# A change to a kernel

A Trainium2 kernel in raw Bass. Each change is traced through the code before it is run; then its result is given, and at the end why.

## The inputs

From the reference program:

~~~python
D_MODEL = 1024
BATCH = 1
SEQ = 256
DEPTH = 2
CHUNK = 64
Q_BLOCK = 128
HEAD_DIM = 64
A_HEADS = 4
B_HEADS = 8
C_HEADS = 8
IDX_HEADS = 4
IDX_DIM = 64
TOPK_MAX = 256
N_BRANCHES = 3
D_FF = 4 * D_MODEL
PLE_DIM = 256
ROPE_THETA = 10000.0
EPS = 1e-6
A_QK = A_HEADS * 2 * HEAD_DIM
A_V = A_HEADS * 2 * HEAD_DIM
A_WIDTH = A_V
B_WIDTH = B_HEADS * HEAD_DIM
C_WIDTH = C_HEADS * HEAD_DIM
IN_SPLITS = (A_QK, A_QK, A_V, B_WIDTH, B_WIDTH, B_WIDTH, C_WIDTH, C_WIDTH, C_WIDTH,
             IDX_HEADS * IDX_DIM, IDX_DIM, IDX_HEADS, N_BRANCHES * D_MODEL)
W_IN_COLS = (2 * A_QK + A_V + 3 * B_WIDTH + 3 * C_WIDTH + IDX_HEADS * IDX_DIM + IDX_DIM
             + IDX_HEADS + N_BRANCHES * D_MODEL)
RET_HEADS = 4
RET_DK = 128
RET_DV = 256
RET_QK = RET_HEADS * RET_DK
RET_V = RET_HEADS * RET_DV
ROPE_BASE = 10000.0
HG_HEADS = 8
HG_DK = 128
HG_DV = 128
HG_K = HG_HEADS * HG_DK
HG_V = HG_HEADS * HG_DV
HG_BLOCK = 16
SWA_HQ = 16
SWA_HKV = 4
SWA_HD = 64
SWA_WINDOW = 128
def setup_inputs(seed=0):
    out = dict(first_inputs(seed))
    for name, value in second_inputs(seed + 1).items():
        if name != "x":
            out[name + "_2"] = value
    return out
def setup_inputs(seed=0):
    import zlib
    import numpy as np
    out = dict(_drawn_inputs(seed))
    spreads = {}
    factors = {'c_q_norm': 4.73,
     'c_k_norm': 4.968,
     'ple_norm': 4.416,
     'hgrn_norm_g_2': 24.697,
     'swa_sinks_2': 31.155}
    for name, (base, spread) in spreads.items():
        noise = np.random.default_rng([zlib.crc32(name.encode()), seed]).standard_normal(out[name].shape)
        drawn = base * np.exp(spread * noise) if base else spread * noise
        out[name] = __import__('jax').numpy.asarray(drawn.astype(out[name].dtype))
    for name, factor in factors.items():
        out[name] = (out[name] * factor).astype(out[name].dtype)
    return out
~~~

## The kernel

This version passes the check below. Parts that the changes do not touch are left out, as marked.

~~~python
import math
from contextlib import ExitStack
import numpy as np
import concourse.bass as bass
from concourse import mybir
F32 = mybir.dt.float32
F32R = mybir.dt.float32r
I32 = mybir.dt.int32
ALU = mybir.AluOpType
ACT = mybir.ActivationFunctionType
AX = mybir.AxisListType.X
P = 128
S = 256
T = S // P
D = 1024
KD = D // P
HD = 64
CH = 64
NB = 512
RAW = 4
SPLIT = 3
# ... lines 22 to 27 left out
HG_PAIR = 2 * HG_BLOCK
# ... lines 29 to 31 left out
N_EXPERTS = 8
# ... lines 33 to 37 left out
SCALE = HD ** -0.5
MAGIC = 1.5 * 2.0 ** 23
def shape_constants():
    q, k = np.arange(S), np.arange(S)
    r = np.arange(P)
    parts = {}
    parts["ident"] = np.eye(P)
# ... lines 45 to 47 left out
    parts["chunk_mask"] = by_tile(np.where(chunk_ok, 0.0, NEG))
    by_pair = lambda m: np.concatenate([m[:P, :P], m[P:]], 1)
    parts["chunk_pair"] = by_pair(np.where(chunk_ok, 0.0, NEG))
    parts["window_pair"] = by_pair(np.where(window_ok, 0.0, NEG))
# ... lines 52 to 58 stand in the diff
    late = (r // HG_BLOCK) % 2 == 1
    after_middle = same & late[:, None] & late[None, :] & (r[:, None] <= r[None, :])
    before_middle = same & ~late[:, None] & ~late[None, :] & (r[:, None] > r[None, :])
    parts["from_middle"] = after_middle * 1.0 - before_middle * 1.0
    parts["pair_upto"] = (same & (r[:, None] <= r[None, :])) * 1.0
    parts["pair_later"] = (same & (r[:, None] > r[None, :])) * 1.0
    in_pair = r[:, None] // HG_PAIR == np.arange(P // HG_PAIR)[None, :]
    parts["in_pair"] = np.concatenate([in_pair, in_pair & ~late[:, None]], 1) * 1.0
    half = 64
    inv = (1.0 / (np.float32(10000.0) ** np.linspace(0, 1, half, dtype=np.float32))).astype(np.float32)
    ang = (q.astype(np.float32)[:, None] * inv[None, :]).astype(np.float64)
    parts["ret_cos"] = by_tile(np.cos(ang))
    parts["ret_sin"] = by_tile(np.sin(ang))
    inv1 = np.float32(10000.0) ** (-np.arange(0, HD, 2, dtype=np.float32) / HD)
    parts["inv_freq"] = np.broadcast_to(inv1, (P, HD // 2))
    parts["slots"] = np.broadcast_to(r, (P, P))
    e = np.arange(N_EXPERTS)
    parts["tie_first"] = np.broadcast_to((e[None, :] < e[:, None]).reshape(1, -1) * 1.0, (P, 64))
# ... lines 77 to 80 left out
    return np.concatenate([np.asarray(a, np.float32) for a in parts.values()], 1), at
def parameter_columns(inputs):
    to_columns = lambda x: np.asarray(x).reshape(DEPTH, KD, P).transpose(2, 0, 1).reshape(P, -1)
    to_all = lambda x: np.broadcast_to(np.asarray(x).reshape(1, -1), (P, np.asarray(x).size))
    heads = [np.asarray(inputs[name]) for name in ("a_q_norm", "a_k_norm", "c_q_norm", "c_k_norm", "idx_k_norm")]
    return np.concatenate([to_columns(inputs[name]) for name in ("attn_norm", "mlp_norm", "ple_norm")]
                          + [to_all(np.stack(heads, 1))] + [to_all(inputs[name]) for name in ("a_subln", "swa_sinks_2", "a_lambda")], 1)
def column_tiles(name, layer, rows, c0, n, role="block", block=None):
# ... lines 89 to 128 left out
def product(use, name, of_layer, c0, n, rows=KD, **kw):
    return dict(use=use, tiles=list(column_tiles(name, of_layer, rows, c0, n)), **kw)
def turned(src, dst, chunks=KD, **kw):
    return dict(dict(src=src, dst=dst, cols=[k * P for k in range(chunks)], banks=[4, 5, 6, 7][:chunks // 2],
                     source="ready", waits=[1, 0, 1, 0][:chunks // 2], gain=None, half=False, low={}, after={}), **kw)
def by_tokens(banks=None):
    return turned("X", "HT", tokens=True, banks=banks, waits=[1] * 4)
def given(dst, chunks, first=0):
    return dict(dst=dst, first=first, banks=[7] * chunks, low={}, after={})
def schedule():
    out = []
    ALL = [0, 1, 2, 3]
    def add(kind, **kw):
        out.append(dict(kind=kind, **kw))
# ... lines 143 to 145 left out
    x = turned("X", "HT", gain=("attn_norm", 0), source="x", waits=[0] * 4)
    first = {0: [(x, [0, 1], 0)], 1: [(x, [2, 3], 0)]}
    for l in range(DEPTH):
# ... lines 149 to 164 left out
        ya = turned("P", "YT", 4, waits=[1, 0])
# ... lines 166 to 182 left out
        pt = turned("PLE", "YT", 2, source="ple", waits=[0])
# ... lines 184 to 190 left out
    for l in range(DEPTH):
# ... lines 192 to 221 left out
        if l % 2 == 0:
            add("mlp", use="swiglu", alpha=ALPHA, ln=2 * l + 1, load=2 * l + 2, turned=x, token_begin=x, token_end=2 * l + 2,
                tiles=list(ffn_tiles("ffn_w_gate_2", "ffn_w_up_2", "ffn_w_down_2", l // 2,
                                     [(0, D_FF_2 % NB)] + [(c, NB) for c in range(D_FF_2 % NB, D_FF_2, NB)], True)))
        else:
            tiles = list(ffn_tiles("moe_w_gate_2", "moe_w_up_2", "moe_w_down_2", l // 2,
                                   [(c, NB) for c in range(0, D_EXP, NB)], False))
            add("route", layer=l // 2, ln=2 * l + 1, load=2 * l + 2, turned=x, token_begin=x, expert_tiles=tiles[:SPLIT - 1])
# ... lines 230 to 234 left out
def build(nc, a, out, const_at):
    stages = schedule()
    with ExitStack() as ctx:
        def sb(name, shape, dt=F32):
            return ctx.enter_context(nc.sbuf_tensor(name, [P] + shape, dt))
        def sem(name):
            return ctx.enter_context(nc.semaphore(name))
        raw = sb("weights_raw", [RAW, TILE])
        WH = sb("weights_high", [SPLIT, TILE], F32R)
        WL = sb("weights_low", [SPLIT, TILE], F32R)
        X = sb("x_residual", [T, D])
        HT = [sb(f"h_transposed_{part}", [KD, S], F32R) for part in ("high", "low")]
        YT = [sb(f"y_transposed_{part}", [KD, S], F32R) for part in ("high", "low")]
        RTR = sb("router_high_low", [KD, 2 * N_EXPERTS], F32R)
# ... lines 249 to 254 stand in the diff
        S2 = sb("scratch2", [T, D])
        QKT = sb("qk_transposed", [2, NB])
        PT = sb("weights_transposed", [2, 384])
        n_const = sum(w for _, w in const_at.values())
        at_constants = nc.sbuf_base
        CONST = sb("constants", [n_const])
# ... lines 261 to 265 left out
        PARAM = sb("parameters", [6 * KD + DEPTH * (5 * HD + P + 16)])
        at = [0, 6 * KD, 6 * KD + DEPTH * 5 * HD, 6 * KD + DEPTH * (5 * HD + P), 6 * KD + DEPTH * (5 * HD + P + 16)]
# ... lines 268 to 282 left out
        GCOS = sb("rope_cos_gained", [2, T, 2, HD])
        GSIN = sb("rope_sin_gained", [2, T, 2, HD])
# ... lines 285 to 289 left out
        PS = ctx.enter_context(nc.psum_tensor("banks", [P, 8, NB], F32))
# ... lines 291 to 293 left out
        G = PR[:, :, 2048:3072]
        GS, GB = PR[:, :, 0:1024], PR[:, :, 512:1536]
        PLE = PRf[:, 4992:5504].rearrange("p (t d) -> p t d", t=T)
        buf = dict(X=X, HT=HT, PLE=PLE, YT=YT, P=PR, GB=GB, YH=YH, G=G, GS=GS, MERGED=MERGED, S0=S0, S1=S1, S2=S2)
# ... lines 298 to 303 stand in the diff
        operand = dict(HT=[x.rearrange("p k (t c) -> p k t c", t=T) for x in HT],
                       YT=[x.rearrange("p k (t c) -> p k t c", t=T) for x in YT],
                       YC=[by_chunk(PR_R[:, :, 3072:3584]), by_chunk(PR_R[:, :, 3584:4096])],
                       YS=[by_chunk(PR_R[:, :, 2048:3072]), by_chunk(S1_R[:])])
        def C(name):
# ... lines 309 to 314 stand in the diff
        IDXM = S1f[:, 1536:1920]
        IS, ISW, EQ, GT, EQT = (S2f[:, i * 384:(i + 1) * 384] for i in range(5))
        by_tile = lambda x: (x[:, 0:P], x[:, P:3 * P])
        SQ = sb("square_sums", [T])
# ... lines 319 to 321 left out
        ROUTE = PRf[:, 6464:6592].rearrange("p (t i e) -> p t i e", t=T, i=4)
        ROUTER = PRf[:, 6400:6464].rearrange("p (k e) -> p k e", k=KD)
        RT = PRf[:, 6144:6400].rearrange("p (i t e) -> p i t e", i=2, t=T)
        STATE = S1f[:, 0:1024].rearrange("p (s v) -> p s v", s=8)
        HA = S1f[:, 1024:1536].rearrange("p (b t q) -> p b t q", b=2, t=T)
        QS = S1f[:, 1536:2048].rearrange("p (b q) -> p b q", b=2)
        LAMB = PR[:, 0, 1536:1536 + DEPTH * 4 * HD].rearrange("p (l i d) -> p l i d", l=DEPTH, i=4)
# ... lines 329 to 352 left out
        const_in = sem("constants_loaded")
# ... lines 354 to 364 left out
        turned = sem("bank_turned")
# ... lines 366 to 375 left out
        values_read = sem("values_read")
        token_full = sem("first_token_tile_full")
        dve_to_act = sem("vector_to_scalar")
        act_to_dve = sem("scalar_to_vector")
# ... lines 380 to 385 stand in the diff
        index_read = sem("index_scores_read")
        index_equal = sem("index_equal_ready")
        index_turned = sem("index_equal_turned")
        index_copied = sem("index_equal_copied")
# ... lines 390 to 434 left out
            def add(self, name, k=1):
                self.n[name] = self.n.get(name, 0) + k
                return self.n[name]
        for n, st in enumerate(stages):
# ... lines 439 to 451 left out
            return st["parts"] if "parts" in st else [st] if "tiles" in st else []
        def steps_of(st):
            return [(part, n) for part in st["parts"] for n in range(len(part["tiles"]))]
# ... lines 455 to 483 left out
        for st in stages:
# ... lines 485 to 521 left out
            return buffer[:, slot, 0:tile["rows"] * tile["width"]].rearrange("p (k c) -> p k c", k=tile["rows"])
# ... lines 523 to 530 left out
        for st in stages:
# ... lines 532 to 536 left out
        def _(sp):
            sp.dma_start(X[:], a["x"][0].rearrange("(t p) d -> p t d", p=P)).then_inc(x_in, 16)
            for h, tile in enumerate(static_tiles):
                if h == RAW:
                    sp.dma_start(PARAM[:, 6 * KD:], a["parameters"][:, 6 * KD:at[4]]).then_inc(param_in, 16)
                    sp.dma_start(CONST[:, P:], a["shape_constants"][:, P:]).then_inc(const_in, 16)
                    sp.dma_start(LAMB.rearrange("p l i d -> p (l i d)"), a["parameters"][:, at[4]:]).then_inc(const_in, 16)
                    sp.dma_start(POSI[:], a["positions"]).then_inc(const_in, 16)
# ... lines 545 to 569 left out
        def _(pe):
            c = Count()
            ident = C("ident")
            def tile_products(h, tile, out_of, lhs, first, last, done=0, part=0, parts=1, tokens=None, signal=False):
                if part == 0:
                    pe.wait_ge(low_ready, h + 1 + done)
                high, low = tile_view(WH, h % SPLIT, tile), tile_view(WL, h % SPLIT, tile)
                for k in range(part * tile["rows"] // parts, (part + 1) * tile["rows"] // parts):
                    begin, end = first and k == 0, last and k == tile["rows"] - 1
                    for t in range(len(out_of)) if tokens is None else tokens:
                        nc.tensor.matmul(out_of[t], lhs(0, k, t), high[:, k], start=begin, stop=False)
                        nc.tensor.matmul(out_of[t], lhs(0, k, t), low[:, k], start=False, stop=False)
                        mm = nc.tensor.matmul(out_of[t], lhs(1, k, t), high[:, k], start=False, stop=end)
# ... lines 583 to 618 left out
                            tr = nc.tensor.transpose(PS[:, t["banks"][b], k * P:(k + 1) * P], X[:, b // 2, col:col + P], ident)
# ... lines 620 to 622 left out
                            tr = nc.tensor.transpose(PS[:, t["banks"][b], at:at + P],
                                                     buf[t["src"]][:, i, t["cols"][k]:t["cols"][k] + P], ident)
# ... lines 625 to 632 left out
            def wait_operand(p, tile):
                if "tokens" in p.get("turned", {}):
                    wait_low(p["turned"]["low"][3])
                elif "turned" in p:
                    wait_low(p["turned"]["low"][(p.get("chunk", 0) + tile["k"] + tile["rows"] - 1) // 2])
                if "given" in p:
                    wait_low(p["given"]["low"][tile["k"] + tile["rows"] - 1])
# ... lines 640 to 652 left out
            def begin_by_tokens(x, tiles, run):
                for t in range(T):
                    turn_banks(x, [2 * t, 2 * t + 1])
                    for n, tile in enumerate(tiles):
                        wait_low(x["low"][2 * t + n])
# ... lines 658 to 680 left out
                    first = st["parts"][0]["tiles"][0]
# ... lines 682 to 701 left out
            def pair_scores(bank, same_keys=False):
# ... lines 703 to 705 left out
                for cols, q, keys in ((slice(0, P), 0, P), (slice(P, 3 * P), 1, 2 * P)):
                    for h in range(2):
                        rows = slice(h * HD, (h + 1) * HD)
                        mm = nc.tensor.matmul(PS[:, bank + h, cols], z[rows, q * P:(q + 1) * P], zk[rows, S:S + keys],
                                              start=True, stop=True)
                return mm
            def values_turned(g, n, weights, v0, col):
                wait_low(g["after"][n])
                for kt, cols, at in ((0, slice(0, S), 0), (1, slice(P, S), S)):
                    for h in range(2):
                        mm = nc.tensor.matmul(PS[h * HD:(h + 1) * HD, 7, col + cols.start:col + cols.stop], PR[:, kt, v0[h]:v0[h] + HD],
                                              weights[:, h, at:at + cols.stop - cols.start], start=kt == 0, stop=kt == 1)
                mm.then_inc(turned, 1)
                turned_in[7] = g["low"][n]
# ... lines 720 to 735 left out
            def pairs(st):
# ... lines 737 to 744 left out
                def values_combined(n):
# ... lines 746 to 748 left out
                    for t in range(T):
                        for kt in range(t + 1):
                            mm = nc.tensor.matmul(PS[:, 4, t * P:(t + 1) * P], PT[:, 0, (kt + t) * P:(kt + t + 1) * P],
                                                  PR[:, kt, v0:v0 + P], start=kt == 0, stop=kt == t)
                    mm.then_inc(values_full, 1)
                    c.add("values")
                def turn_scaled(n):
                    pe.wait_ge(probs_scaled, c.add("scaled"))
                    pe.wait_ge(qk_copied, c.of("qk"))
                    wait_low(st["given"]["after"][n])
# ... lines 759 to 800 left out
                else:
                    pair_scores(4).then_inc(scores_full, 1)
                    for n in range(N):
# ... lines 804 to 813 left out
                        values_turned(st["given"], n, PT, pair_cols(use, n)[2], S)
                if use == "C":
# ... lines 816 to 818 left out
                    step(st, *hold[0], inside={2: lambda: (pe.wait_ge(index_roped, c.add("roped")), pe.wait_ge(values_read, c.of("values")), start_turn_qk(4608, 0, 4, keys=KI))})
                    index_scores(0)
                    start_turn_qk(4608 + P, 0, 4, keys=KI)
                    step(st, *hold[1], inside={2: index_scores_and_sticks})
# ... lines 823 to 860 stand in the diff
                    z = qk_turned_in()
                    nc.tensor.matmul(PS[:, 5, 0:S], z[:, S:S + P], z[:, 0:S], start=True, stop=True)
                    nc.tensor.matmul(PS[:, 5, S:S + P], z[:, S + P:2 * S], z[:, P:S], start=True,
                                     stop=True).then_inc(ret_scores, 1)
# ... lines 865 to 867 left out
                for n in range(RET_HEADS):
# ... lines 869 to 876 left out
                    for t in range(T):
                        for kt in range(t + 1):
                            mm = nc.tensor.matmul(PS[:, 6 + n % 2, t * S:(t + 1) * S],
                                                  PT[:, n % 2, (kt + t) * P:(kt + t + 1) * P],
                                                  PR[:, kt, 1024 + n * S:1024 + (n + 1) * S], start=kt == 0, stop=kt == t)
                    mm.then_inc(ret_values, 1)
            def hgrn_scale(st):
                fill = steps_of(st)
                def sums(t):
                    if t:
                        pe.wait_ge(hg_sums_read, c.add("hg_sums"))
                    for bank, which in ((4, FROM_MIDDLE), (6, PAIR_LATER)):
                        for nb in range(2):
                            for half in range(2):
                                mm = nc.tensor.matmul(PS[:, bank + nb, :], which, LOGF[half][:, t, nb * NB:(nb + 1) * NB],
                                                      start=half == 0, stop=half == 1)
                    mm.then_inc(hg_sums, 1)
# ... lines 894 to 900 left out
                for n in range(HG_HEADS):
                    for t in range(T):
                        o = (n * T + t) * 8
                        mm = nc.tensor.matmul(PS[:, 4, o:o + 8], S0[:, t, n * P:(n + 1) * P], C("in_pair"),
                                              start=True, stop=True)
                mm.then_inc(hg_decay_full, 1)
# ... lines 907 to 909 left out
            def hgrn_heads(st):
                blocks = S // HG_PAIR
                per_tile = P // HG_PAIR
                def scores(n):
                    z = qk_turned_in()
                    c.add("hg_scores")
                    for t in range(T):
                        mm = nc.tensor.matmul(PS[:, 7, t * P:(t + 1) * P], z[:, S + t * P:S + (t + 1) * P],
                                              z[:, t * P:(t + 1) * P], start=True, stop=True)
                    mm.then_inc(hg_scores, 1)
                def keys_values(n):
# ... lines 921 to 923 left out
                    for g in range(blocks - 1):
                        t, r = g // per_tile, g % per_tile
                        rows = slice(HG_PAIR * r, HG_PAIR * (r + 1))
                        mm = nc.tensor.matmul(PS[:, 2 + r, t * P:(t + 1) * P], S2[rows, t, n * P:(n + 1) * P],
                                              PR[rows, t, 1024 + n * P:1024 + (n + 1) * P], start=True, stop=True,
                                              tile_position=(rows.start, 0))
                    mm.then_inc(kv_full, 1)
                def output(n):
# ... lines 932 to 940 left out
                    for g in range(1, blocks):
# ... lines 942 to 944 left out
                        mm = nc.tensor.matmul(PS[HG_PAIR * r:HG_PAIR * (r + 1), bank, t * P:(t + 1) * P],
# ... lines 946 to 948 left out
                        mm.then_inc(state_used, 1)
# ... lines 950 to 1030 left out
                    parts = tile["rows"] if any(part for _, _, part in inner) else 1
# ... lines 1032 to 1036 left out
            def route(st):
                for t in range(T):
# ... lines 1039 to 1042 left out
                    for k in range(KD):
                        wait_low(st["turned"]["low"][2 * t + k // 4])
                        for xp in range(2):
                            mm = nc.tensor.matmul(PS[:, t, 0:16], HT[xp][:, k, t * P:(t + 1) * P], RTR[:, k, :],
                                                  start=k == 0 and xp == 0, stop=k == KD - 1 and xp == 1)
                    keep_busy(8 if t == 0 else 0, 2)
                mm.then_inc(pe_to_dve, 1)
                keep_busy(11, 2)
                pe.wait_ge(dve_to_pe, c.add("dve_to_pe"))
                nc.tensor.matmul(PS[:, 1, 0:8], C("strict")[:, 0:P], ROUTE[:, 0, 1, 0:8], start=True, stop=True)
                nc.tensor.matmul(PS[:, 1, 8:16], C("ones"), ROUTE[:, 0, 1, 0:8], start=True, stop=False)
                nc.tensor.matmul(PS[:, 1, 8:16], C("strict")[:, 0:P], ROUTE[:, 1, 1, 0:8], start=False, stop=True)
                nc.tensor.matmul(PS[:, 1, 16:24], C("ones"), ROUTE[:, 0, 1, 0:8], start=True, stop=False)
                nc.tensor.matmul(PS[:, 1, 16:24], C("ones"), ROUTE[:, 1, 1, 0:8], start=False,
                                 stop=True).then_inc(pe_to_dve, 1)
            def experts(st):
                pe.drain().then_inc(choice_turned, 1)
                keep_busy(8, 2)
                def gather(m, kk, bank=5):
# ... lines 1062 to 1065 left out
                    for k in range(4):
                        f = kk * 4 + k
                        for t in range(T):
                            mm = nc.tensor.matmul(PS[:, bank, k * P:(k + 1) * P], X[:, t, f * P:(f + 1) * P],
# ... lines 1070 to 1139 left out
        def _(act):
            c = Count()
            split = [0]
            def high_part(h, tile, done=0):
# ... lines 1144 to 1146 left out
                nc.scalar.activation(tile_view(WH, h % SPLIT, tile), tile_view(raw, h % RAW, tile),
                                     ACT.Copy).then_inc(high_ready, 1)
# ... lines 1149 to 1157 left out
            def setup(st):
                act.dma_start(C("ident"), a["shape_constants"][:, 0:P]).then_inc(ident_in, 16)
# ... lines 1160 to 1162 left out
            def tables():
                act.wait_ge(dve_to_act, c.add("dve_to_act"))
                nc.scalar.activation(COS.rearrange("p t f -> p (t f)"), COS.rearrange("p t f -> p (t f)"), ACT.Sin)
                nc.scalar.activation(SIN.rearrange("p t f -> p (t f)"), SIN.rearrange("p t f -> p (t f)"), ACT.Sin)
                nc.scalar.activation(LAME.rearrange("p l i -> p (l i)"), LAME.rearrange("p l i -> p (l i)"),
                                     ACT.Exp).then_inc(act_to_dve, 1)
# ... lines 1169 to 1182 left out
            def copy_turned(t, banks):
                dst = buf[t["dst"]][0]
                for b in banks:
                    bank = t["banks"][b]
                    act.wait_ge(turned, t["low"][b])
# ... lines 1188 to 1198 left out
            def copy_given(g, n, col):
                act.wait_ge(turned, g["low"][n])
                nc.scalar.activation(operand[g["dst"]][0][:, g["first"] + n], PS[:, 7, col:col + S].rearrange("p (t c) -> p t c", t=T),
                                     ACT.Copy).then_inc(x_high, 1)
# ... lines 1203 to 1210 left out
            def beside(st, step):
                if step == "tables":
                    return tables()
                if step.startswith("qk_squares"):
# ... lines 1215 to 1218 left out
                    nc.scalar.activation(S0[:], PR[:, :, q0:q0 + D], ACT.Square).then_inc(act_to_dve, 1)
                if step.startswith("out_squares"):
                    cols = PR[:, :, 2048:3072]
                    nc.scalar.activation(cols, cols, ACT.Silu).then_inc(act_to_dve, 1)
# ... lines 1223 to 1225 left out
                if step == "bounds2" and st["layer"] > 0:
                    act.wait_ge(dve_to_act, c.add("dve_to_act"))
                    nc.scalar.activation(S2[:, 0], S2[:, 0], ACT.Exp).then_inc(act_to_dve, 1)
# ... lines 1229 to 1231 left out
                if k == 0:
                    act.wait_ge(dve_to_act, c.add("dve_to_act"))
                    act.drain()
                    nc.scalar.activation(hf, hf, ACT.Sigmoid).then_inc(act_to_dve, 1)
                if k == (3 if st["layer"] == 0 else 5):
                    act.wait_ge(dve_to_act, c.add("dve_to_act"))
                    nc.scalar.activation(S0[:], S0[:], ACT.Ln)
                if k == 6:
# ... lines 1240 to 1244 left out
                    nc.scalar.activation(LOGF[0], S0[:], ACT.Copy).then_inc(act_to_dve, 1)
            def ahead(p, n):
                split_to(p["h0"] + n + SPLIT)
# ... lines 1248 to 1280 left out
            def copy_qk(bank, cols=2 * S):
                n = c.add("qk")
                act.wait_ge(qk_turned, n)
                nc.scalar.activation(QKT[:, (n - 1) % 2, 0:cols], PS[:, bank, 0:cols], ACT.Copy).then_inc(qk_copied, 1)
# ... lines 1285 to 1290 left out
            def pairs(st):
# ... lines 1292 to 1303 left out
                for n in range(N):
# ... lines 1305 to 1310 left out
                    if use == "W":
                        nc.scalar.activation(EDS[:], SINKD[:], ACT.Exp)
                    act.drain().then_inc(probs_ready, 1)
                    if use == "A":
                        for p, i in shares[n]:
                            ahead(p, i)
# ... lines 1317 to 1321 left out
                        nc.scalar.activation(PT[:, 0], PS[:, 7, 0:384], ACT.Copy).then_inc(probs_act, 1)
                    else:
                        for p, i in shares[n]:
                            ahead(p, i)
# ... lines 1326 to 1328 left out
                        nc.scalar.activation(PT.rearrange("p h k -> p (h k)"), PS[:, 6:8].rearrange("p b c -> p (b c)")[:, 0:768],
                                             ACT.Copy).then_inc(probs_act, 1)
                    for p, i in shares[n]:
                        take(p, i)
                    if use == "A":
                        act.wait_ge(values_full, c.add("values"))
                        nc.scalar.activation(PR[:, :, n * P:(n + 1) * P], PS[:, 4, 0:S].rearrange("p (t d) -> p t d", t=T),
                                             ACT.Copy).then_inc(values_read, 1)
# ... lines 1337 to 1342 stand in the diff
                    copy_qk(4)
                    ahead(*hold[1])
                    index_relu(1)
                    copy_qk(4)
                    take(*hold[1])
                if use == "C":
                    for p, i in hold:
                        step(st, p, i)
# ... lines 1351 to 1372 stand in the diff
                fill = steps_of(st)
                enter(st)
                if st["layer"] == 0:
                    for l in range(DEPTH):
                        act.dma_start(HGN[:, l], a["hgrn_norm_g_2"][l].partition_broadcast(P)).then_inc(hgn_in, 16)
                copy_qk(4)
                for n in range(RET_HEADS):
                    lg = math.log(1.0 - 2.0 ** (-5.0 - n))
                    nc.scalar.activation(S1f[:, n * 384:(n + 1) * 384], C("dist"), ACT.Exp, scale=lg).then_inc(act_to_dve, 1)
                ahead(*fill[0])
                for n in range(1, RET_HEADS):
                    copy_qk(4)
                    take(*fill[n - 1])
                    ahead(*fill[n])
                take(*fill[RET_HEADS - 1])
            def hgrn_scale(st):
                fill = steps_of(st)
                upto, later = (PS[:, b:b + 2].rearrange("p b c -> p (b c)") for b in (4, 6))
                def exps(t):
                    act.wait_ge(hg_sums, c.add("hg_sums"))
                    if t:
                        act.wait_ge(dve_to_act, c.add("dve_to_act"))
                    nc.scalar.activation(S1[:, 0], upto, ACT.Exp).then_inc(act_to_dve, 1)
                    nc.scalar.activation(S2[:, t], later, ACT.Exp).then_inc(act_to_dve, 1)
                    nc.scalar.activation(S1[:, 1], upto, ACT.Exp, scale=-1.0).then_inc(act_to_dve, 1)
# ... lines 1398 to 1406 left out
                nc.scalar.activation(DEC.rearrange("p n t i r -> p (n t i r)"), PS[:, 4, 0:HG_HEADS * T * 8],
                                     ACT.Exp).then_inc(hg_decay_ready, 1)
# ... lines 1409 to 1411 left out
            def hgrn_heads(st):
                def copy_keys_values(n):
# ... lines 1414 to 1418 left out
                    nc.scalar.activation(KV[:, n % 2, 4:7], PS[:, 2:5, P:2 * P], ACT.Copy).then_inc(kv_copied, 1)
                def take_output(n):
                    act.wait_ge(state_used, c.of("state") + (n + 1) * 7)
                    nc.scalar.activation(YH[:, :, n * P:(n + 1) * P],
                                         PS[:, 6, 0:S].rearrange("p (t d) -> p t d", t=T),
                                         ACT.Copy).then_inc(hg_out_read, 1)
# ... lines 1425 to 1440 left out
            def mlp(st):
# ... lines 1442 to 1446 left out
                for n, tile in enumerate(st["tiles"]):
# ... lines 1448 to 1450 left out
                    if turned_block:
# ... lines 1452 to 1454 left out
                        nc.scalar.activation(HIDT[0][:, tb % 2, 0:k].rearrange("p k s -> p (k s)"),
                                             PS[:, bank:bank + 2].rearrange("p b c -> p (b c)")[:, 0:k * S],
                                             ACT.Copy).then_inc(hid_high, 1)
# ... lines 1458 to 1476 left out
            def route(st):
# ... lines 1478 to 1483 left out
                act.wait_ge(dve_to_act, c.add("dve_to_act"))
                nc.scalar.activation(ROUTE[:, :, 2, 0:8], ROUTE[:, :, 2, 0:8], ACT.Exp).then_inc(act_to_dve, 1)
                high_part(STATIC + 1, st["expert_tiles"][1])
                nc.scalar.activation(MERGED[:], X[:], ACT.Copy, scale=ALPHA).then_inc(act_to_dve, 1)
            def experts(st):
                def gather(m, kk, bank=5):
                    act.wait_ge(gathered, m * 2 + kk + 1)
                    nc.scalar.activation(XG[0][:, 4 * kk:4 * kk + 4].rearrange("p k s -> p (k s)"), PS[:, bank, :],
                                         ACT.Copy).then_inc(gathered_high, 1)
                def copy_choice(m, half, bank=5):
                    act.wait_ge(choice_turned, m + 2)
                    nc.scalar.activation(CHOICET[:, half].rearrange("p t s -> p (t s)"), PS[:, bank, 0:S],
                                         ACT.Copy).then_inc(choice_copied, 1)
# ... lines 1497 to 1501 left out
                with act.Fori(0, passes) as i:
                    for e in range(N_EXPERTS):
                        m = i * N_EXPERTS + e
                        for n, tile in enumerate(st["tiles"]):
# ... lines 1506 to 1512 left out
                            if turned_block:
                                tb = turned_block["block"]
                                act.wait_ge(xh_turned, m * J + tb + 1)
                                nc.scalar.activation(HIDT2[0][:, (e * J + tb) % 2].rearrange("p k s -> p (k s)"),
                                                     PS[:, 4, :], ACT.Copy).then_inc(xh_high, 1)
                            ahead = h + SPLIT - 1
# ... lines 1519 to 1523 left out
                        nc.scalar.activation(YE[0].rearrange("p b c -> p (b c)"), PS[:, 6:8].rearrange("p b c -> p (b c)"),
                                             ACT.Copy).then_inc(down_high, 1)
# ... lines 1526 to 1534 left out
        def _(dve):
# ... lines 1536 to 1538 left out
            def low_part(h, tile, done=0):
                dve.wait_ge(high_ready, h + 1 + done)
                v.tensor_tensor(tile_view(WL, h % SPLIT, tile), tile_view(raw, h % RAW, tile),
                                tile_view(WH, h % SPLIT, tile).bitcast(F32), ALU.subtract).then_inc(low_ready, 1)
# ... lines 1543 to 1639 left out
            def low_turned(t, banks):
                high, low = buf[t["dst"]]
# ... lines 1642 to 1661 left out
            def low_given(g, n, col):
                high, low = (x[:, g["first"] + n] for x in operand[g["dst"]])
# ... lines 1664 to 1684 left out
            def ahead(p, n):
                split_to(p["h0"] + n + SPLIT)
# ... lines 1687 to 1745 left out
                    def add(t):
                        if t == 0:
                            dve.wait_ge(token_full, c.add("token", 2))
                        else:
                            dve.wait_ge(tile_used, p["h0"] + n + 1)
                        i = v.scalar_tensor_tensor(out=X[:, t, cols], in0=X[:, t, cols], scalar=p["alpha"],
                                                   in1=PS[:, 2 * tile["pair"] + t], op0=ALU.mult, op1=ALU.add)
                        if t == 1:
                            i.then_inc(dve_evac, 1)
                        stats(t, 1)
                    layer_norm_first(st["token_end"], add)
            def beside(st, step):
# ... lines 1758 to 1854 left out
                if what == "a_scale":
                    group_scale(y_a, 4)
                    keep = 1.0 - (0.8 - 0.6 * math.exp(-0.3 * l))
# ... lines 1858 to 1862 left out
            def forget(st, k):
                hf = PR[:, :, 0:D]
                if k == 6:
                    dve.wait_ge(act_to_dve, c.add("act_to_dve"))
                    v.tensor_tensor(LOGF[1], S0[:], LOGF[0].bitcast(F32), ALU.subtract)
                if k == 0:
                    dve.drain().then_inc(dve_to_act, 1)
                if st["layer"] == 0:
                    if k == 1:
                        dve.wait_ge(act_to_dve, c.add("act_to_dve"))
                        v.tensor_scalar(S0[:], hf, 1e-37, None, ALU.max).then_inc(dve_to_act, 1)
# ... lines 1874 to 1877 left out
                if k == 1:
                    dve.wait_ge(act_to_dve, c.add("act_to_dve"))
# ... lines 1880 to 1885 left out
                if k == 3:
                    dve.drain()
                    v.tensor_scalar(S0[:], S0[:], 1e-37, None, ALU.max).then_inc(dve_to_act, 1)
# ... lines 1889 to 1891 left out
            def bounds(st, k):
                if st["layer"] == 0:
                    return
                if k == 1:
                    dve.wait_ge(lb_in, 16 * DEPTH)
                    v.tensor_tensor(S2[:, 0], S2[:, 0], S2[:, 1], ALU.subtract).then_inc(dve_to_act, 1)
                if k == 2:
                    dve.wait_ge(act_to_dve, c.add("act_to_dve"))
# ... lines 1900 to 1953 left out
            def pairs(st):
# ... lines 1955 to 1982 left out
                        v.tensor_scalar(by_t(RS)[:, :, 1], by_t(RS)[:, :, 1], LAM[:, st["layer"], 1:2], None, ALU.mult)
# ... lines 1984 to 2009 left out
                for n in range(N):
# ... lines 2011 to 2017 left out
                    for p, i in shares[n]:
                        ahead(p, i)
# ... lines 2020 to 2023 left out
                for p, i in hold:
                    ahead(p, i)
                    for what in beside_of(p, i):
                        beside(p, what)
                    take(p, i)
                if use == "A":
                    c.add("scores", 2)
# ... lines 2031 to 2063 stand in the diff
                        index_sums(3)
                        index_top(0)
                    else:
                        index_top(2 * n)
# ... lines 2068 to 2072 left out
                low_given(st["given"], 3, 0)
            def retention(st):
                enter(st)
                fill = steps_of(st)
                def decay(n):
                    m = c.add("ret_scores")
                    dve.wait_ge(ret_scores, m)
                    dve.wait_ge(act_to_dve, c.add("act_to_dve"))
                    if m > 2:
                        dve.wait_ge(ret_values, m - 2)
                    v.scalar_tensor_tensor(out=PT[:, n % 2], in0=PS[:, 5, 0:384], scalar=P ** -0.5,
                                           in1=S1f[:, n * 384:(n + 1) * 384], op0=ALU.mult, op1=ALU.mult).then_inc(ret_decayed, 1)
                ahead(*fill[0])
# ... lines 2086 to 2094 left out
            def hgrn_scale(st):
                enter(st)
                fill = steps_of(st)
                def scale(t):
                    hq, hk = PR[:, t, 3072:4096], PR[:, t, 0:D]
                    dve.wait_ge(act_to_dve, c.add("act_to_dve"))
                    v.tensor_tensor(hq, hq, S1[:, 0], ALU.mult)
                    dve.wait_ge(act_to_dve, c.add("act_to_dve"))
                    v.tensor_tensor(S2[:, t], S2[:, t], hk, ALU.mult)
                    dve.wait_ge(act_to_dve, c.add("act_to_dve"))
# ... lines 2105 to 2107 left out
                dve.drain().then_inc(dve_to_act, 1)
# ... lines 2109 to 2114 left out
            def hgrn_heads(st):
# ... lines 2116 to 2118 left out
                def take_scores(n):
                    m = c.add("hg_scores")
                    dve.wait_ge(hg_scores, m)
                    v.tensor_tensor(HA[:, n % 2], PS[:, 7, 0:S].rearrange("p (t q) -> p t q", t=T),
                                    C("pair_upto").unsqueeze(1).broadcast_to([P, T, P]), ALU.mult).then_inc(hg_masked, 1)
# ... lines 2124 to 2277 left out
            def route(st):
                L = ROUTE[:, :, 0, 0:8]
                high, low = RTR[:, :, 0:N_EXPERTS], RTR[:, :, N_EXPERTS:]
# ... lines 2281 to 2292 left out
                for t in range(T):
                    sq = lambda x: x.rearrange("p (a b) -> p a b", a=8)
                    other = ROUTE[:, t, 0, 0:8].unsqueeze(1).broadcast_to([P, 8, 8])
                    own = ROUTE[:, t, 0, 0:8].unsqueeze(2).broadcast_to([P, 8, 8])
# ... lines 2297 to 2330 left out
            def experts(st):
# ... lines 2332 to 2359 left out
                with dve.Fori(0, passes) as i:
                    for e in range(N_EXPERTS):
                        m = i * N_EXPERTS + e
                        for n, tile in enumerate(st["tiles"]):
# ... lines 2364 to 2376 left out
                            ahead = h + SPLIT - 1
# ... lines 2378 to 2412 left out
def kernel(**inputs):
# ... lines 2414 to 2417 left out
    constants, const_at = shape_constants()
# ... lines 2419 to 2428 left out
~~~

## The check

Each version is built for the chip and then run in the instruction-level simulator with its race detector on. The run must end, and the outputs must be finite and agree with the reference within bounds. A version can fail by a data race, a semaphore race, a deadlock, NaN or inf, wrong values, a read of memory that it has not written, or a refusal by the build. The simulator fills memory that was never written with NaN and refuses most reads of bytes that still belong to an earlier tile. The race detector takes semaphore waits and drains, with what follows from them, as order. Queue order serves between TensorE's matmuls and transposes, except in the row-tile case below; on another engine it does not order a compute instruction's write after an earlier compute instruction's read, whatever the distance. It also counts as data races, when nothing orders them, two engines on one PSUM bank and 32-partition quadrant, reads included; two matmuls from different row tiles of one tiling mode into one bank and quadrant; and two Pool instructions in which different Q7 cores both read or both write the same 16 partitions, the cores being counted from each operand's start partition. A wait on an engine's compute instruction covers its earlier compute instructions. Most reads of SBUF or PSUM bytes last written under another tensor's name are refused, padding included.

## Change 1, to the kernel above

~~~diff
--- before.py
+++ after.py
@@ -52,7 +52,9 @@
     dist = np.concatenate([q[None, :] - r[:, None], r[None, :] - r[:, None]], 1)
     parts["strict"] = (dist > 0) * 1.0
     parts["dist"] = np.where(dist >= 0, dist, 1e6)
-    parts["later"] = (r[:, None] > r[None, :]) * 1.0
+    parts["minus_from"] = (r[:, None] >= r[None, :]) * -1.0
+    parts["minus_ones"] = -np.ones((P, P))
+    parts["mask_ends"] = ((r[:, None] == P - 1) * 1.0 - (r[:, None] == r[None, :] - 1)) * 2.0 ** 100
     parts["upto"] = (r[:, None] <= r[None, :]) * 1.0
     parts["ones"] = np.ones((P, P))
     same = (r[:, None] // HG_PAIR) == (r[None, :] // HG_PAIR)
@@ -249,6 +251,7 @@
         at_projected = nc.sbuf_base
         PR = sb("projected", [T, 4992])
         MERGED = sb("merged", [T, D])
+        at_scratch0 = nc.sbuf_base
         S0 = sb("scratch0", [T, D])
         at_scratch1 = nc.sbuf_base
         S1 = sb("scratch1", [T, D])
@@ -298,6 +301,7 @@
         by_chunk = lambda x: x.rearrange("p t (k c) -> p k t c", c=P)
         PR_R = nc.alloc_sbuf_tensor_at("projected_operand", [P, T, 4992], F32R, offset=at_projected)
         S1_R = nc.alloc_sbuf_tensor_at("scratch1_operand", [P, T, D], F32R, offset=at_scratch1)
+        S0_R = nc.alloc_sbuf_tensor_at("scratch0_operand", [P, T, D], F32R, offset=at_scratch0)
         CONST_R = nc.alloc_sbuf_tensor_at("constants_operand", [P, n_const], F32R, offset=at_constants)
         FROM_MIDDLE, PAIR_LATER = (CONST_R[:, const_at[name][0]:const_at[name][0] + P] for name in ("from_middle", "pair_later"))
         LOGF = [y.rearrange("p k s -> p (k s)").rearrange("p (t d) -> p t d", t=T) for y in YT]
@@ -309,6 +313,14 @@
             n, w = const_at[name]
             return CONST[:, n:n + w]
         S0f, S1f, S2f = (b.rearrange("p t d -> p (t d)") for b in (S0, S1, S2))
+        MINUS_FROM, MINUS_ONES, MASK_ENDS = (CONST_R[:, const_at[name][0]:const_at[name][0] + P]
+                                             for name in ("minus_from", "minus_ones", "mask_ends"))
+        three = lambda x: x.rearrange("p (h k) -> p h k", h=2)
+        parts_of_logs = [x.rearrange("p t d -> p (t d)")[:, at_:at_ + 1280] for x, at_ in ((S1_R, 0), (S0_R, 768))]
+        STICK_SUMMED, STICK_ZERO = [x[:, 0:768] for x in parts_of_logs], [x[:, 768:896] for x in parts_of_logs]
+        STICK_LAST = [[x[:, 256:1280].rearrange("p (i k) -> p i k", i=2)[:, :, 0:P],
+                       x[:, 640:896].rearrange("p (i k) -> p i k", i=2)] for x in parts_of_logs]
+        STICK_LOGS, STICKS, STICK_BANKS = three(S0f[:, 768:1536]), three(S0f[:, 0:768]), PS[:, 5:7, 0:384]
         SM = S2f[:, 0:768].rearrange("p (h k) -> p h k", h=2)
         KI = S2f[:, 1792:2048].rearrange("p (t d) -> p t d", t=T)
         IR = [b.rearrange("p (h k) -> p h k", h=2) for b in (S2f[:, 768:1536], S1f[:, 1024:1792])]
@@ -380,6 +392,7 @@
         dve_to_pe = sem("vector_to_tensor")
         pe_to_dve = sem("tensor_to_vector")
         stick_scores = sem("stick_scores_full")
+        stick_constants = sem("stick_constants_rounded")
         stick_logs = sem("stick_logs_ready")
         stick_later = sem("stick_later_full")
         stick_weights = sem("stick_weights_ready")
@@ -823,38 +836,43 @@
             def sticks(st):
                 fill = steps_of(st)
                 def scores():
+                    for h in range(2):
+                        own = PS[:, 5 + h, 0:384].rearrange("p (i k) -> p i k", i=3)[:, 0:3:2]
+                        nc.tensor.matmul(own, MINUS_FROM, MASK_ENDS.unsqueeze(1).broadcast_to([P, 2, P]), start=True, stop=False)
                     z = qk_turned_in()
                     for h in range(2):
                         rows = slice(h * HD, (h + 1) * HD)
-                        nc.tensor.matmul(PS[:, 5 + h, 0:S], z[rows, S:S + P], z[rows, 0:S], start=True, stop=True)
-                        mm = nc.tensor.matmul(PS[:, 5 + h, S:S + P], z[rows, S + P:2 * S], z[rows, P:S],
-                                              start=True, stop=True)
+                        nc.tensor.matmul(PS[:, 5 + h, 0:P], z[rows, S:S + P], z[rows, 0:P], start=False, stop=False)
+                        nc.tensor.matmul(PS[:, 5 + h, P:S], z[rows, S:S + P], z[rows, P:S], start=False, stop=False)
+                        mm = nc.tensor.matmul(PS[:, 5 + h, S:S + P], z[rows, S + P:2 * S], z[rows, P:S], start=False, stop=True)
                     mm.then_inc(stick_scores, 1)
+                def later_sums():
+                    for i, x in enumerate(STICK_SUMMED):
+                        for h in range(2):
+                            nc.tensor.matmul(PS[:, 5 + h, 0:384], MINUS_FROM, x[:, h * 384:(h + 1) * 384], start=i == 0, stop=False)
+                    for i in range(2):
+                        for h in range(2):
+                            mm = nc.tensor.matmul(PS[:, 5 + h, P:3 * P].rearrange("p (i k) -> p i k", i=2), MINUS_ONES,
+                                                  STICK_LAST[i][h], start=False, stop=i == 1)
+                    mm.then_inc(stick_later, 1)
                 for n in range(4):
                     m = c.add("stick")
                     if n == 0:
                         pe.wait_ge(index_read, c.of("index_read"))
+                        pe.wait_ge(stick_constants, 1)
                     scores()
                     step(st, *fill[2 * n])
-                    early = 2 if n == 0 else 1
-                    for part in range(early):
+                    for part in range(2):
                         tile_step(*fill[2 * n + 1], part, 4)
                     pe.wait_ge(stick_logs, m)
-                    for h in range(2):
-                        lg = S0f[:, 768 + h * 384:768 + (h + 1) * 384]
-                        nc.tensor.matmul(PS[:, 5 + h, 0:P], C("later"), lg[:, 0:P], start=True, stop=True)
-                        nc.tensor.matmul(PS[:, 5 + h, P:S], C("later"), lg[:, P:S], start=True, stop=False)
-                        nc.tensor.matmul(PS[:, 5 + h, P:S], C("ones"), lg[:, S:S + P], start=False, stop=True)
-                        mm = nc.tensor.matmul(PS[:, 5 + h, S:S + P], C("later"), lg[:, S:S + P], start=True, stop=True)
-                    mm.then_inc(stick_later, 1)
+                    later_sums()
                     if n < 3:
                         start_turn_qk(1536 + (n + 1) * P, 2048 + (n + 1) * P, 4)
-                    for part in range(early, 4):
+                    for part in range(2, 4):
                         tile_step(*fill[2 * n + 1], part, 4)
                     enter(st["n"])
                     pe.wait_ge(stick_weights, m)
-                    values_turned(st["given"], n, S0f[:, 0:768].rearrange("p (h k) -> p h k", h=2),
-                                  [2560 + n * P, 2560 + n * P + HD], 0)
+                    values_turned(st["given"], n, STICKS, [2560 + n * P, 2560 + n * P + HD], 0)
             def retention(st):
                 fill = steps_of(st)
                 def scores():
@@ -1337,6 +1355,11 @@
                     else:
                         copy_given(st["given"], n, S)
                 if use == "A":
+                    if st["layer"] == 0:
+                        act.wait_ge(const_in, 16)
+                        at_ = const_at["minus_from"][0]
+                        nc.scalar.activation(CONST_R[:, at_:at_ + 3 * P], CONST[:, at_:at_ + 3 * P],
+                                             ACT.Copy).then_inc(stick_constants, 1)
                     ahead(*hold[0])
                     copy_qk(4)
                     index_relu(0)
@@ -1351,22 +1374,26 @@
             def sticks(st):
                 fill = steps_of(st)
                 enter(st)
-                z, w = PS[:, 5:7, 0:384], S1f[:, 0:768].rearrange("p (h k) -> p h k", h=2)
+                w = three(S1f[:, 0:768])
+                nc.scalar.preload_act_table_set("natural_log_exp_and_others")
                 for n in range(4):
+                    ahead(*fill[2 * n])
                     act.wait_ge(stick_scores, c.add("stick_scores"))
-                    nc.scalar.activation(w, z, ACT.Abs)
+                    nc.scalar.activation(w, STICK_BANKS, ACT.Abs)
                     act.drain()
                     nc.scalar.activation(w, w, ACT.Exp, scale=-1.0)
                     act.drain()
                     nc.scalar.activation(w, w, ACT.Ln, bias=1.0).then_inc(act_to_dve, 1)
                     if n:
                         copy_given(st["given"], n - 1, 0)
-                    ahead(*fill[2 * n])
+                    nc.scalar.activation(STICKS, STICK_BANKS, ACT.Copy)
+                    act.wait_ge(dve_to_act, c.add("dve_to_act"))
+                    nc.scalar.activation(three(STICK_SUMMED[0]), STICK_LOGS, ACT.Copy).then_inc(act_to_dve, 1)
                     ahead(*fill[2 * n + 1])
                     if n < 3:
                         copy_qk(4)
                     act.wait_ge(dve_to_act, c.add("dve_to_act"))
-                    nc.scalar.activation(S0f[:, 0:768], S0f[:, 0:768], ACT.Exp).then_inc(act_to_dve, 1)
+                    nc.scalar.activation(STICKS, STICKS, ACT.Exp).then_inc(stick_weights, 1)
                     take(*fill[2 * n + 1])
                 copy_given(st["given"], 3, 0)
             def retention(st):
@@ -2031,33 +2058,24 @@
             def sticks(st):
                 enter(st)
                 fill = steps_of(st)
-                three = lambda x: x.rearrange("p (h k) -> p h k", h=2)
-                sides = lambda x: x.rearrange("p (h i k) -> p h i k", h=2, i=3)[:, :, 0:3:2]
-                keep = C("strict")[:, 0:P].unsqueeze(1).unsqueeze(1).broadcast_to([P, 2, 2, P])
-                soft, logs, z = three(S0f[:, 0:768]), three(S0f[:, 768:1536]), PS[:, 5:7, 0:384]
+                for x in STICK_ZERO:
+                    v.tensor_scalar(x, C("ident"), 0.0, None, ALU.mult)
                 for n in range(4):
-                    m = c.add("stick")
+                    ahead(*fill[2 * n])
                     dve.wait_ge(act_to_dve, c.add("act_to_dve"))
-                    v.scalar_tensor_tensor(out=logs, in0=z, scalar=0.0, in1=three(S1f[:, 0:768]), op0=ALU.max, op1=ALU.add)
-                    if n:
-                        dve.wait_ge(turned, st["given"]["low"][n - 1])
-                    dve.drain()
-                    v.tensor_tensor(soft, z, logs, ALU.subtract)
-                    dve.drain()
-                    v.tensor_tensor(sides(S0f[:, 768:1536]), sides(S0f[:, 768:1536]), keep, ALU.mult).then_inc(stick_logs, 1)
+                    v.scalar_tensor_tensor(out=STICK_LOGS, in0=STICK_BANKS, scalar=0.0, in1=three(S1f[:, 0:768]), op0=ALU.max,
+                                           op1=ALU.add).then_inc(dve_to_act, 1)
                     if n:
                         low_given(st["given"], n - 1, 0)
-                    ahead(*fill[2 * n])
+                    dve.wait_ge(act_to_dve, c.add("act_to_dve"))
+                    v.tensor_tensor(three(STICK_SUMMED[1]), STICK_LOGS, three(STICK_SUMMED[0].bitcast(F32)), ALU.subtract).then_inc(stick_logs, 1)
                     if n == 0:
                         index_sums(0)
                         index_sums(1)
                     else:
                         index_top(2 * n - 1)
-                    dve.drain()
-                    dve.wait_ge(stick_later, m)
-                    v.tensor_tensor(soft, soft, PS[:, 5:7, 0:384], ALU.subtract).then_inc(dve_to_act, 1)
-                    dve.wait_ge(act_to_dve, c.add("act_to_dve"))
-                    v.tensor_tensor(sides(S0f[:, 0:768]), sides(S0f[:, 0:768]), keep, ALU.mult).then_inc(stick_weights, 1)
+                    dve.wait_ge(stick_later, c.add("stick"))
+                    v.tensor_tensor(STICKS, STICKS, STICK_BANKS, ALU.add).then_inc(dve_to_act, 1)
                     ahead(*fill[2 * n + 1])
                     if n == 0:
                         index_sums(2)
~~~

### Trace

1. The diff, hunk by hunk.
- Constants: `later` goes; `minus_from`, `minus_ones`, `mask_ends` come (three adjacent blocks of 128 columns, 256 columns net).
- `at_scratch0` and `S0_R`: an F32R alias over S0.
- Views: `MINUS_FROM`, `MINUS_ONES`, `MASK_ENDS` on `CONST_R`; `STICK_SUMMED`, `STICK_ZERO`, `STICK_LAST` on `S1_R` and `S0_R`; `STICK_LOGS`, `STICKS` on S0f; `STICK_BANKS` = banks 5, 6.
- New semaphore `stick_constants`.
- PE `sticks`: mask matmuls, score matmuls split and with `start=False`, `later_sums`.
- ACT `pairs`: rounding copy CONST to `CONST_R`, behind `act.wait_ge(const_in, 16)`.
- ACT `sticks`: table preload, copy to `STICKS`, copy to `STICK_SUMMED[0]`, Exp signals `stick_weights`.
- DVE `sticks`: zero writes, low part, add; drains, `keep` products and the `turned` wait go.

2. The constants copy. The SP queue prints three DMAs on one semaphore:
`sp.dma_start(CONST[:, P:], ...).then_inc(const_in, 16)`, `sp.dma_start(LAMB..., ...).then_inc(const_in, 16)`, `sp.dma_start(POSI[:], ...).then_inc(const_in, 16)`.
No wait stands between them, so the total is 48 and all three are in flight together. The new wait is `act.wait_ge(const_in, 16)`. Does 16 mean that the CONST load has landed? The Trainium skill, "DMA: Bandwidth & Descriptors", states that completion is not FIFO per issuing engine, and that with DMAs sharing a semaphore a later DMA's early increments can fill the count. LAMB or POSI, both far smaller than CONST, can supply the 16 alone. Only 48 names the CONST load. Taken alone, with no earlier order, this is a wait that different increments can meet.

3. Is the wait already dead when ACT reaches it? It sits in `pairs` with `use == "A"`, layer 0, after the loop over n. ACT has by then waited on `dve_to_act` in `tables()`, whose Exp acts on LAME, and on PE results that follow the DVE softmax. If DVE waited for 48 beforehand, ACT inherits that order, all three increments precede the new wait and the read of CONST is ordered. DVE's own wait on `const_in` is in lines left out. The printed lines give a threshold of 16 against three unordered increments of 16 and no printed wait at 48. The suspicion stays open.

4. Names on the constants. The copy reads `CONST[:, at_:at_+384]` and writes the same bytes as `CONST_R`, once, at layer 0. The three parts are inserted consecutively, so 384 columns cover exactly them. PE waits `stick_constants >= 1` at n = 0 before `scores()`; at layer 1 the value is still 1. Values -1, 0 and ±2^100 survive rounding. CONST grows by 1 KiB a partition; the total cannot be formed.

5. Views in columns. S1_R: SUMMED[0] 0:768, ZERO[0] 768:896, LAST[0][0] = {256:384, 768:896}, LAST[0][1] = {640:768, 768:896}. S0_R, offset 768: SUMMED[1] 768:1536, ZERO[1] 1536:1664, LAST[1][0] = {1024:1152, 1536:1664}, LAST[1][1] = {1408:1536, 1536:1664}. Each first block is columns 256:384 of head h; each second block is zero. All are written under the `_R` name before `later_sums`: ZERO and SUMMED[1] by DVE before the `stick_logs` increment, SUMMED[0] by ACT, which DVE waits for. IR[1] at S1f 1024:1792 and IDXM at 1536:1920 lie clear of S1 0:896.

6. Names across trips. Trip n: ACT writes `w` (S1, 0:768); DVE reads it as S1 and writes `STICK_LOGS` (S0); ACT reads those as S0 and writes S1_R; DVE reads `STICK_LOGS` as S0 and SUMMED[0] through a bitcast of S1_R, then writes S0_R in place. Trip n+1 overwrites both under the plain names before reading. Every read follows a write under its own name.

7. Handshake counts per trip. `act_to_dve`: incremented by Ln and by the SUMMED[0] copy, waited twice by DVE. `dve_to_act`: incremented by the logs op and by the add, waited twice by ACT. `stick_logs`, `stick_later`, `stick_weights`, `stick_scores`: one each, m = 1..4 in layer 0. The chain for one trip: scores, Ln, logs, copy, low part, `later_sums`, add, Exp, `values_turned`. `copy_qk(4)` waits for `start_turn_qk`, issued after `later_sums`, which needs only the ACT copy issued earlier. No cycle shows. The moved `ahead(*fill[2 * n])` goes up to tile h0+n+SPLIT-1, whose slot is freed by a tile PE used before this trip; `split_to` is left out.

8. Banks 5 and 6. ACT issues `activation(STICKS, STICK_BANKS, Copy)` after Ln, and DVE reads `STICK_BANKS` after Ln's increment. Do two engines read one bank at once? For n ≥ 1, `copy_given` waits only on `turned`; the PE increment it waits for belongs to trip n-1. For n = 0 nothing at all stands between Ln and the copy. The wait `act.wait_ge(dve_to_act, ...)` comes after the copy, not before it. DVE's `scalar_tensor_tensor(in0=STICK_BANKS)` waits only on Ln. So the ACT copy and the DVE op read banks 5, 6, all quadrants, with no order either way. The Trainium skill, "PSUM — Partial Sum Buffer", says a ScalarE read with a VectorE read on one bank and quadrant collides, and the check counts it. In the old code ACT's last read of these banks was Abs, before two drains and Ln. This race holds on every schedule, from trip 0.

9. Row tiles. The mask matmuls contract over 128 rows; the score matmuls use 64 rows, head h into bank 5+h. Different row tiles of the 64-row mode go to different banks, and the mask belongs to another tiling mode, so the rule is not met.

10. Values. The mask gives sum over k ≥ m of -`mask_ends`[k, j] = 2^100·([j-1 ≥ m] - 1): 0 for j > m, -2^100 otherwise. `start=True` clears the bank; columns 0:128 and 256:384 accumulate, 128:256 overwrite. Masked entries: softplus 0, Exp 0, finite. Unmasked: z - sum from key onward of softplus equals the old `soft` minus later sums. In `later_sums`, i = 0 starts each bank over 0:384 and the rest accumulate; the `MINUS_ONES` term adds tile 1's totals to 128:256 and zero to 256:384. The arithmetic agrees.

11. Other orders. `STICKS` written at n ≥ 1 follows `stick_scores`, issued after `values_turned` of n-1, which covers PE's read. `later_sums` overwriting the banks follows `stick_logs`, which follows the SUMMED[0] copy and so ACT's earlier bank read. The zero writes have no printed drain before them; `enter` is left out.

12. Weighing. One fault and one open suspicion stand. The `const_in` wait comes first in program order, but it may be covered by an inherited wait at 48, since attention A has used the masks in CONST by then; it is possible, not certain. The double read of banks 5 and 6 in step 8 follows wholly from printed lines and arises at trip 0 of layer 0 on every schedule. The forecast is a data race on those banks, with the semaphore race as the second candidate.

Verdict before the run: it fails with a data race (chance of passing: 4 in 100).

### Result

The version failed with a data race.

~~~text
PsumBankConflict: PSUM bank conflict (core 0): DVE READ(banks) and the earlier Activation READ(banks) both use PSUM bank 5, partitions 0-31, and nothing orders them: the earlier instruction is Activation instruction #91 and engine DVE is only synchronized with Activation instructions through #90.
Prior Instruction I-19222 : ACT Activation out=[dt.float32@scratch0_set:[[2048, 128], [1, 768]]] in=[dt.float32@banks_set+2560:[[4096, 128], [512, 2], [1, 384]], 0, 1, 0] func=ActivationFunctionType.Copy 
Current Instruction I-24183 : DVE TensorScalarPtr wait:S[scalar_to_vector]>=4 out=[dt.float32@scratch0_set+768:[[2048, 128], [1, 768]]] in=[dt.float32@banks_set+2560:[[4096, 128], [512, 2], [1, 384]], 0, dt.float32@scratch1_set:[[2048, 128], [1, 768]]] op0=AluOpType.max reverse0=False op1=AluOpType.add reverse1=False apply_transpose=False is_tensor_scalar_addr=False is_scalar_tensor_tensor=True is_tensor_tensor_scan=False negate_second_output=False  update:S[vector_to_scalar]++1
~~~

## Trying a fix

Step 8 found it: Activation #91 is `STICK_BANKS` into `STICKS`; DVE's `scalar_to_vector>=4` covers only #90, the Ln. The repair must put the copy before Ln's increment, after the drains. Step 2's suspected `const_in` wait is raised too: 48 counts all three printed loads.

~~~diff
--- before.py
+++ after.py
@@ -1357,5 +1357,5 @@
                 if use == "A":
                     if st["layer"] == 0:
-                        act.wait_ge(const_in, 16)
+                        act.wait_ge(const_in, 48)
                         at_ = const_at["minus_from"][0]
                         nc.scalar.activation(CONST_R[:, at_:at_ + 3 * P], CONST[:, at_:at_ + 3 * P],
@@ -1384,8 +1384,8 @@
                     nc.scalar.activation(w, w, ACT.Exp, scale=-1.0)
                     act.drain()
+                    nc.scalar.activation(STICKS, STICK_BANKS, ACT.Copy)
                     nc.scalar.activation(w, w, ACT.Ln, bias=1.0).then_inc(act_to_dve, 1)
                     if n:
                         copy_given(st["given"], n - 1, 0)
-                    nc.scalar.activation(STICKS, STICK_BANKS, ACT.Copy)
                     act.wait_ge(dve_to_act, c.add("dve_to_act"))
                     nc.scalar.activation(three(STICK_SUMMED[0]), STICK_LOGS, ACT.Copy).then_inc(act_to_dve, 1)
~~~

DVE's wait on Ln now covers the bank copy. Writing `STICKS` earlier remains safe: `stick_scores` follows the previous `values_turned` on PE, which waited for `stick_weights`. No handshake count changes, and no tensor grows. The three printed increments reach 48, so that wait can end. Remaining risks are left-out increments of `const_in`, the zero writes after `enter`, and later faults that the early stop hid. A pass is likely. Chance of passing: 85 in 100.

The patched version passed the check.

The pass confirms that a copy ahead of Ln's increment orders both reads; the patched version was not run on a chip. This cures the fault and gives up the overlap of the copy with VectorE's read. The try's word "must" was too strict: the copy could also stand beside the Abs, or between the wait on `dve_to_act` and the copy to `STICK_SUMMED[0]`, after VectorE's read. Whether 16 was a fault at `const_in` is not shown by this pass: the earlier waits that might cover it are left out.

## Why change 1 failed

The rule comes from the Trainium skill, "PSUM — Partial Sum Buffer": two engines may not use one bank and 32-partition quadrant at once, even when both only read. Before the change, ScalarE's last read of these banks was the Abs, ahead of Ln's increment. A chip would be harmed: that page reports an error status and mostly wrong data for colliding readers when the reads overlap.

The trace in hindsight. Step 8 decided it and named both instructions, and the run bears it out. The column ranges of step 5 hold as well.

The doubt of steps 2 and 3 was not what the failing run reported: the message names only the two bank reads. The patched version raises the wait to 48, so its pass does not tell whether 16 would have served; that rests on VectorE's left-out wait, and on what ScalarE inherits from it. Step 7 rested on `split_to` and step 11 on `enter`, both left out; the patched version passed with both as they stand.

To carry over. When a change adds or moves a ScalarE read of a PSUM bank that VectorE also reads, check that waits or drains, directly or through another engine, order the two: for instance that the read is, or stands before, the compute instruction whose increment VectorE waits on before its own read, or that it stands after a wait on VectorE's read. Two reads of one bank and quadrant need that order as much as a write does.
